# A change to a kernel

A Trainium2 kernel in raw Bass. Each change is traced through the code before it is run; then its result is given, and at the end why.

## The inputs

From the reference program:

~~~python
D_MODEL = 1024
BATCH = 1
SEQ = 256
DEPTH = 2
N_GMLP_GROUPS = 8
GMLP_GROUP_DIM = 64
GMLP_WIDTH = N_GMLP_GROUPS * GMLP_GROUP_DIM
CHUNK = 128
N_SB_HEADS = 8
SB_HEAD_DIM = 64
SB_WIDTH = N_SB_HEADS * SB_HEAD_DIM
SB_BLOCK = 128
EVEN_IN_WIDTH = 2 * GMLP_WIDTH + 3 * SB_WIDTH
EVEN_MIX_WIDTH = GMLP_WIDTH + SB_WIDTH
CONV_WIDTH = D_MODEL
CONV_K = 3
N_GROUPS = 4
EXPERTS_PER_GROUP = 8
N_EXPERTS = N_GROUPS * EXPERTS_PER_GROUP
EXPERT_TOP_K = 2
EXPERT_FF = 512
EPS = 1e-6
N_EVEN = (DEPTH + 1) // 2
N_ODD = DEPTH // 2
kernel_name = "hybrid_gmlp_stickbreak_shortconv_hmoe"
_drawn_inputs = setup_inputs
def setup_inputs(seed: int = 0) -> dict:
    key = jax.random.key(seed)
    ks = jax.random.split(key, 18)
    f32 = jnp.float32
    nrm = lambda k, shape, scale: jax.random.normal(k, shape, f32) * scale
    return {
        "x": jax.random.normal(ks[0], (BATCH, SEQ, D_MODEL), f32),
        "even_w_in": nrm(ks[1], (N_EVEN, D_MODEL, EVEN_IN_WIDTH), D_MODEL ** -0.5),
        "even_w_out": nrm(ks[2], (N_EVEN, EVEN_MIX_WIDTH, D_MODEL), EVEN_MIX_WIDTH ** -0.5),
        "gmlp_w_s": nrm(ks[3], (N_EVEN, N_GMLP_GROUPS, CHUNK, CHUNK), CHUNK ** -0.5),
        "gmlp_b_s": 1.0 + nrm(ks[4], (N_EVEN, N_GMLP_GROUPS, CHUNK), 0.1),
        "gmlp_v_gain": 1.0 + nrm(ks[5], (N_EVEN, N_GMLP_GROUPS, GMLP_GROUP_DIM), 0.05),
        "odd_w_in": nrm(ks[6], (N_ODD, D_MODEL, 3 * CONV_WIDTH), D_MODEL ** -0.5),
        "odd_conv_w": nrm(ks[7], (N_ODD, CONV_K, CONV_WIDTH), CONV_K ** -0.5),
        "odd_w_out": nrm(ks[8], (N_ODD, CONV_WIDTH, D_MODEL), CONV_WIDTH ** -0.5),
        "norm_mix": 1.0 + nrm(ks[9], (DEPTH, D_MODEL), 0.05),
        "norm_ffn": 1.0 + nrm(ks[10], (DEPTH, D_MODEL), 0.05),
        "router_group": nrm(ks[11], (DEPTH, D_MODEL, N_GROUPS), D_MODEL ** -0.5),
        "router_expert": nrm(ks[12], (DEPTH, N_GROUPS, D_MODEL, EXPERTS_PER_GROUP), D_MODEL ** -0.5),
        "w_gate": nrm(ks[13], (DEPTH, N_EXPERTS, D_MODEL, EXPERT_FF), D_MODEL ** -0.5),
        "w_up": nrm(ks[14], (DEPTH, N_EXPERTS, D_MODEL, EXPERT_FF), D_MODEL ** -0.5),
        "w_down": nrm(ks[15], (DEPTH, N_EXPERTS, EXPERT_FF, D_MODEL), EXPERT_FF ** -0.5),
        "norm_final": 1.0 + nrm(ks[16], (D_MODEL,), 0.05),
    }
def setup_inputs(seed=0):
    import zlib
    import numpy as np
    out = dict(_drawn_inputs(seed))
    spreads = {}
    factors = {}
    for name, (base, spread) in spreads.items():
        noise = np.random.default_rng([zlib.crc32(name.encode()), seed]).standard_normal(out[name].shape)
        drawn = base * np.exp(spread * noise) if base else spread * noise
        out[name] = __import__('jax').numpy.asarray(drawn.astype(out[name].dtype))
    for name, factor in factors.items():
        out[name] = (out[name] * factor).astype(out[name].dtype)
    return out
~~~

## The kernel

This version passes the check below. Parts that the changes do not touch are left out, as marked.

~~~python
from contextlib import ExitStack, contextmanager
import concourse.bass as bass
from concourse import mybir
F32 = mybir.dt.float32
F32R = mybir.dt.float32r
BF16 = mybir.dt.bfloat16
I32 = mybir.dt.int32
ALU = mybir.AluOpType
ACT = mybir.ActivationFunctionType
AX_X = mybir.AxisListType.X
P = 128
D = 1024
S = 256
TT = S // P
# ... lines 15 to 20 left out
NE = G * EG
FF = 512
CAP = 32
NP = P // CAP
# ... lines 25 to 27 left out
RANKS = 256
# ... lines 29 to 34 left out
TRI = 3
TURNS = NE // TRI
MAX_MORE = (S - 1) // CAP
MAX_TOTAL = 2 * S // CAP
# ... lines 39 to 88 left out
def trunk(nc, x_in, even_first, even_second, even_w_in, even_w_out, gmlp_w_s, gmlp_b_s, columns,
          odd_first, odd_w_in, odd_w_out, norm_gains, router, expert_weights_in, last_down, norm_final, out):
    with ExitStack() as ctx:
# ... lines 92 to 137 left out
        def temp(cols):
            at = used_m[0]
            used_m[0] += cols
            assert used_m[0] <= 3080
            return m[:, at:at + cols]
        xg = temp(TRI * K * CAP).rearrange("p (i k c) -> p i k c", i=TRI, k=K)
        last_hhT = xg[:, TRI - 1, 0:4, :].rearrange("p k c -> p (k c)")
        sel = temp(TT * TRI * CAP).rearrange("p (t c) -> p t c", t=TT)
# ... lines 146 to 168 left out
        below16, ones16, ident16, diag16 = (sb(n, P, BF16) for n in ("below16", "ones16", "ident16", "diag16"))
        chosen = sb("chosen", TT * NE, BF16)[:, :].rearrange("p (t e) -> p t e", t=TT)
        count = sb("count", S + 1)
# ... lines 172 to 183 left out
        rstd = sb("rstd", TT)
        ssv = sb("ssv", TT * NH)
        rsv = sb("rsv", TT * NH)
        pos = sb("pos", TT * (NE + 1))
        cw = sb("cw", TT * (NE + 1))
        extra = sb("extra", 2 * NE + 1, I32)
        psum = ctx.enter_context(nc.psum_tensor("psum", [P, 8, 512], F32))
        bank = [psum[:, i, :] for i in range(8)]
        score = [psum[:, 0, :], psum[:, 1, :], psum[:, 2:4, 0:S]]
        GU, YB, XB, BB = bank[4], bank[5], bank[6], bank[7]
# ... lines 194 to 209 left out
        dve_step, act_step = sem("dve_step"), sem("act_step")
# ... lines 211 to 240 left out
        chosen_ready, rank_ready, extra_ready = sem("chosen_ready"), sem("rank_ready"), sem("extra_ready")
        counts_ready = sem("counts_ready")
        sel_ready, gathered = sem("sel_ready"), sem("gathered")
# ... lines 244 to 247 left out
        xs = [{n: sem(f"x{n}{l}") for n in (
            "landed", "gate", "sel", "gathered", "raw", "xg", "gu", "silu", "h", "hhT", "turned", "evac", "y", "yy", "done")}
# ... lines 250 to 286 left out
        def further(eng):
            total = eng.value_load(extra[0:1, 2 * NE:2 * NE + 1], min_val=0, max_val=MAX_TOTAL)
            @contextmanager
            def each():
                with eng.Fori(0, NE) as e:
                    blocks = eng.value_load(extra[0:1, bass.ds(e, 1)], min_val=0, max_val=MAX_MORE)
                    before = eng.value_load(extra[0:1, bass.ds(e + NE, 1)], min_val=0, max_val=MAX_TOTAL)
# ... lines 294 to 304 left out
        def _(sp):
# ... lines 306 to 342 left out
            def whole(l, e, i, former):
                at = third(l, (i - 1) % TRI)
                sp.wait_ge(y_ready, after(l, former))
                sp.dma_start(ring[:, SLOT * 3 * at:SLOT * 3 * (at + 1)], expert_weights_in[l, e]).then_inc(whole_landed[at], 16)
# ... lines 347 to 431 left out
        def _(pool):
            steps = [0]
            def link(ins):
                steps[0] += 1
                ins.then_inc(pool_step, 1)
                pool.wait_ge(pool_step, steps[0])
            def ramp(t, base, step, chan, op, fill):
                link(pool.affine_select(out=t[:, :], in_=t[:, :], compare_op=op, fill=fill, base=base,
# ... lines 440 to 447 left out
            pool.memset(ones16[:, :], 1.0)
            link(pool.memset(cw[:, :], 0.0))
# ... lines 450 to 454 left out
            pool.tensor_copy(below16[:, :], below[:, :])
            pool.tensor_copy(ident16[:, :], ident[:, :])
            pool.tensor_copy(diag16[:, :], diag[:, :])
            pool.iota(count[:, :], [[1, S + 1]], base=0, channel_multiplier=0, allow_small_or_imprecise_dtypes=True)
            pool.memset(pos[:, :], 0.0)
            link(pool.iota(rank32[:, :], [[-1, NE]], base=NE, channel_multiplier=0,
# ... lines 461 to 464 left out
            for l in range(2):
                gain = gains[:, 2 * l + 1, :].unsqueeze(2)
                last = pool.tensor_tensor(rw[:, l], rw[:, l], gain.to_broadcast([P, K, G + NE]), ALU.mult)
            last.then_inc(router_ready, 1)
        @block.scalar
        def _(act):
            steps = [0]
            def link(ins):
                steps[0] += 1
                ins.then_inc(act_step, 1)
                act.wait_ge(act_step, steps[0])
# ... lines 476 to 497 left out
            def norm_even(n):
# ... lines 499 to 504 left out
                def turned_hi(j):
                    act.wait_ge(turned, j + 1)
                    for kk in range(2):
                        k = 2 * j + kk
                        last = act.activation(hT_hi[:, k, :], bank[4 + j][:, kk * S:(kk + 1) * S], ACT.Copy,
# ... lines 510 to 538 left out
            def norm_ffn_roots(l):
                def root(t):
                    link(act.activation(squares, x[:, t, :], ACT.Square, accum_out=ssq[:, t:t + 1]))
                    act.activation(ssq[:, t:t + 1], ssq[:, t:t + 1], ACT.Sqrt, bias=eps[:, 0:1],
                                   scale=1.0 / D).then_inc(std_ready, 1)
                def copy_turned(t):
                    act.wait_ge(x_turned, 4 * l + 2 * t + 1)
                    act.activation(xT[:, 0:HK, P * t:P * (t + 1)], bank[4 + 2 * t][:, :].rearrange("p (k q) -> p k q", k=HK),
# ... lines 547 to 555 left out
            def even():
# ... lines 557 to 570 left out
                def logs(g):
                    for i in (LATE, 0, 1):
                        act.wait_ge(clip_ready, 3 * g + (i + 1) % 3 + 1)
                        ins = act.activation(att[i], att[i], ACT.Exp)
                        if i != 1:
                            link(ins)
                    link(ins)
# ... lines 578 to 588 left out
                for t in range(TT):
                    act.wait_ge(v_ready, t + 1)
                    act.activation(v[:, t, :], bank[6 + t][:, :], ACT.Gelu, scale=rstd[:, t:t + 1]).then_inc(v_gelu, 1)
# ... lines 592 to 614 left out
                act.activation(mix_hi[0][:, 6:8, :], bank[4][:, :].rearrange("p (j t) -> p j t", j=2),
# ... lines 616 to 652 left out
            def moe(l):
                act.wait_ge(tops_ready, l + 1)
                for t in range(TT):
                    act.activation(gs[:, t, :], lg[:, t, :], ACT.Exp, bias=gneg[:, t:t + 1], scale=rstd[:, t:t + 1],
                                   accum_out=gsum[:, t:t + 1])
                    last = act.activation(ex[:, t, :], ml[:, t, 0:NE], ACT.Exp, bias=eneg[:, t:t + 1],
                                          scale=rstd[:, t:t + 1])
# ... lines 660 to 703 left out
            act.activation(fin[:, 1, :], fin[:, 1, :], ACT.Copy, scale=rstd[:, 1:2]).then_inc(final_ready, 1)
# ... lines 705 to 707 left out
        def _(dve):
            steps = [0]
            def link(ins):
                steps[0] += 1
                ins.then_inc(dve_step, 1)
                dve.wait_ge(dve_step, steps[0])
            def update(l):
                def add(t, c, out, count):
                    dve.wait_ge(out, count)
                    xt = x[:, t, 512 * c.start:512 * c.stop].rearrange("p (c d) -> p c d", d=512)
                    dve.tensor_tensor(xt, psum[:, 2 * t + c.start:2 * t + c.stop, :], xt, ALU.add).then_inc(x_new, 1)
                add(0, slice(0, 2), o_ready, (TT + 1) * l + 1)
                invert(l, 0)
                add(1, slice(0, 1), half_out, l + 1)
                add(1, slice(1, 2), o_ready, (TT + 1) * l + 2)
            def invert(l, t):
                dve.wait_ge(std_ready, TT * l + t + 1)
                dve.reciprocal(rstd[:, t:t + 1], ssq[:, t:t + 1]).then_inc(rstd_ready, 1)
# ... lines 726 to 731 left out
            def norm_even(n):
                L, l = (L_ODD, 1) if n else (L_EVEN, 0)
                def raw_lo(i):
                    dve.wait_ge(hi_made, i + 1)
                    for k in PIECES[i]:
                        last = dve.scalar_tensor_tensor(out=hT_lo[0][:, k, :], in0=x_raw[:, k, :], scalar=gains[:, 0, k:k + 1],
                                                        in1=hT_hi[:, k, :].bitcast(F32), op0=ALU.mult, op1=ALU.subtract)
                    last.then_inc(lo_made, 1)
                def turned_lo(j):
                    dve.wait_ge(hi_made, len(PIECES) + j + 1)
                    for kk in range(2):
                        k = 2 * j + kk
                        last = dve.scalar_tensor_tensor(out=hT_lo[l][:, k, :], in0=bank[4 + j][:, kk * S:(kk + 1) * S],
                                                        scalar=gains[:, n, k:k + 1], in1=hT_hi[:, k, :].bitcast(F32),
                                                        op0=ALU.mult, op1=ALU.subtract)
# ... lines 747 to 764 left out
                dve.reciprocal(rstd[:, :], ssq[:, :]).then_inc(norm_inv, 1)
                dve.wait_ge(norm_inv, l + 1)
                for t in range(TT):
                    dve.tensor_scalar(rdiag[:, t, :], ident[:, :], rstd[:, t:t + 1], -1.0,
                                      ALU.mult, ALU.mult).then_inc(norm_diag, 1)
            def take_scales(l):
                dve.wait_ge(scales_out, l + 1)
                dve.tensor_copy(token_scale[l], bank[(2, 6)[l]][:, 0:S]).then_inc(scales_ready, 1)
# ... lines 773 to 775 left out
            def copy_turned(l, t):
                dve.wait_ge(x_turned, 4 * l + 2 * t + 2)
                dve.tensor_copy(xT[:, HK:K, P * t:P * (t + 1)],
                                bank[5 + 2 * t][:, :].rearrange("p (k q) -> p k q", k=HK)).then_inc(xT_dve, 1)
            def even():
# ... lines 781 to 787 left out
                for j in range(2):
                    dve.wait_ge(q_ready, j + 1)
                    dve.scalar_tensor_tensor(out=qT[:, 2 * j:2 * j + 2, :], in0=bank[j][:, :].rearrange("p (j t) -> p j t", j=2),
                                             scalar=HD ** -0.5, in1=per_token(token_scale[0]),
                                             op0=ALU.mult, op1=ALU.mult).then_inc(q_taken, 1)
                lo(2)
                for j in range(2):
                    dve.wait_ge(k_ready, j + 1)
                    dve.tensor_tensor(kT[:, 2 * j:2 * j + 2, :], bank[6 + j][:, :].rearrange("p (j t) -> p j t", j=2),
                                      per_token(token_scale[0]), ALU.mult).then_inc(k_taken, 1)
# ... lines 798 to 813 left out
                for t in range(TT):
                    dve.wait_ge(vv_ready, t + 1)
                    dve.tensor_scalar(vv[:, t, :], bank[4 + t][:, :], rstd[:, t:t + 1], None, ALU.mult).then_inc(vv_taken, 1)
                lo(4)
                for t in range(TT):
                    dve.wait_ge(v_gelu, t + 1)
                    link(dve.tensor_tensor(vsq, v[:, t, :], v[:, t, :], ALU.mult))
                    ins = dve.tensor_reduce(ssv[:, NH * t:NH * (t + 1)], vsq.rearrange("p (g c) -> p g c", g=NH),
                                            AX_X, ALU.add)
                    ins.then_inc(ssv_ready, 1) if t == TT - 1 else link(ins)
                clip(1)
                dve.wait_ge(stdv_ready, 1)
                link(dve.reciprocal(rsv[:, :], ssv[:, :]))
                for t in range(TT):
                    vg = v[:, t, :].rearrange("p (g c) -> p g c", g=NH)
                    dve.tensor_tensor(vg, vg, rsv[:, NH * t:NH * (t + 1)].unsqueeze(2).to_broadcast([P, NH, HD]),
                                      ALU.mult).then_inc(vn_ready, 1)
                dve.wait_ge(av_ready, 1)
                dve.tensor_copy(att_out, bank[6][:, :].rearrange("p (j t) -> p j t", j=2)).then_inc(av_taken, 1)
                softplus(1)
                def scale_u(j):
                    dve.wait_ge(u_ready, j + 1)
                    dve.tensor_tensor(uT[:, 2 * j:2 * j + 2, :], bank[4 + j][:, :].rearrange("p (j t) -> p j t", j=2),
                                      per_token(token_scale[0]), ALU.mult).then_inc(u_scaled, 1)
                scale_u(0)
                dve.wait_ge(ws_loaded, 16)
                for j in range(2):
                    dve.tensor_tensor(ws[:, 4 * j:4 * j + 4, :], ws[:, 4 * j:4 * j + 4, :],
                                      upto[:, :].unsqueeze(1).to_broadcast([P, 4, P]), ALU.mult).then_inc(ws_ready, 1)
# ... lines 843 to 845 left out
                def gated(j):
                    if j % 2 == 0:
                        dve.wait_ge(gate_ready, j // 2 + 1)
                    g3 = bank[6 + j // 2][:, S * (j % 2):S * (j % 2 + 1)].rearrange("p (c t) -> p c t", c=2)
                    mixed = vsq[:, S * (j % 2):S * (j % 2 + 1)]
                    link(dve.scalar_tensor_tensor(out=mixed.rearrange("p (c t) -> p c t", c=2), in0=g3,
                                                  scalar=colsT[:, 24 + j:25 + j],
                                                  in1=bs[:, j, :].unsqueeze(1).to_broadcast([P, 2, P]),
                                                  op0=ALU.mult, op1=ALU.add))
                    dve.wait_ge(u_gelu, j // 2 + 1)
                    dve.tensor_tensor(uT[:, j, :], mixed, uT[:, j, :], ALU.mult).then_inc(gate_made, 1)
# ... lines 857 to 874 left out
                dve.tensor_tensor(mix_lo[0][:, 6:8, :], bank[4][:, :].rearrange("p (j t) -> p j t", j=2),
                                  mix_hi[0][:, 6:8, :].bitcast(F32), ALU.subtract).then_inc(even_lo, 1)
                lo(6)
            def odd():
# ... lines 879 to 882 left out
                def c_copy(s):
                    for j in range(2):
# ... lines 885 to 887 left out
                        dve.tensor_tensor(cbuf[:, 2 * j:2 * j + 2, :], bank[j][:, :].rearrange("p (j t) -> p j t", j=2),
                                          per_token(scale_squared), ALU.mult).then_inc(pc_taken, 1)
                def product(s):
                    for j in range(2):
                        dve.wait_ge(ph_ready, 2 * s + j + 1)
                        dve.wait_ge(pc_taken, 2 * s + j + 1)
                        dve.tensor_tensor(ybuf[:, 2 * j:2 * j + 2, PAD:], bank[2 + j][:, :].rearrange("p (j t) -> p j t", j=2),
                                          cbuf[:, 2 * j:2 * j + 2, :], ALU.mult).then_inc(y_made, 1)
                def conv(s):
                    dve.wait_ge(y_made, 2 * s + 2)
                    if s:
                        dve.wait_ge(mix_lo_made, 2)
                    for tap in range(CONV):
                        for j in range(4):
                            w = colsT[:, tap * K + 4 * s + j:tap * K + 4 * s + j + 1]
                            src = ybuf[:, j, tap:tap + S]
                            if tap == 0:
                                ins = dve.tensor_scalar(cv[:, j, :], src, w, None, ALU.mult)
                            else:
                                ins = dve.scalar_tensor_tensor(out=cv[:, j, :], in0=src, scalar=w, in1=cv[:, j, :],
                                                               op0=ALU.mult, op1=ALU.add)
                        link(ins)
                    for j in range(2):
                        ins = dve.tensor_tensor(cv[:, 2 * j:2 * j + 2, :], cv[:, 2 * j:2 * j + 2, :],
                                                per_token(token_scale[1]), ALU.mult)
                    link(ins)
                def gate(s):
                    for j in range(2):
                        dve.wait_ge(pb_ready, 2 * s + j + 1)
                        c2 = cv[:, 2 * j:2 * j + 2, :]
                        dve.tensor_tensor(c2, bank[4 + j][:, :].rearrange("p (j t) -> p j t", j=2), c2,
                                          ALU.mult).then_inc(mix_made, 1)
                def mixer_lo(s):
                    for j in range(2):
                        dve.wait_ge(mix_hi_made, 2 * s + j + 1)
                        rows2 = slice(4 * s + 2 * j, 4 * s + 2 * j + 2)
                        dve.tensor_tensor(mix_lo[1][:, rows2, :], cv[:, 2 * j:2 * j + 2, :], mix_hi[1][:, rows2, :].bitcast(F32),
                                          ALU.subtract).then_inc(mix_lo_made, 1)
                lo(1)
                take_scales(1)
                link(dve.tensor_tensor(scale_squared, token_scale[1], token_scale[1], ALU.mult))
                link(dve.memset(ybuf[:, :, 0:PAD], 0.0))
                c_copy(0)
                lo(2)
                product(0)
                lo(3)
                conv(0)
                gate(0)
                mixer_lo(0)
                lo(4)
                c_copy(1)
                lo(5)
                product(1)
                lo(6)
                conv(1)
                gate(1)
                mixer_lo(1)
                lo(7)
            def fillers():
                for lt in (ml[:, :, NE:], pair8[:, :, 2:]):
                    ins = dve.memset(lt, -4 * BIG)
                link(ins)
            def route(l):
                def token_route(t):
                    dve.wait_ge(logits_ready, TT * l + t + 1)
                    raw = bank[4 + t]
                    link(dve.tensor_reduce(gmax[:, t:t + 1], raw[:, 0:G], AX_X, ALU.max))
                    link(dve.scalar_tensor_tensor(out=gs[:, t, :], in0=raw[:, 0:G], scalar=gmax[:, t:t + 1],
                                                  in1=rank32[:, 0:G], op0=ALU.is_equal, op1=ALU.mult))
                    link(dve.tensor_reduce(gidx[:, t:t + 1], gs[:, t, :], AX_X, ALU.max))
                    link(dve.tensor_scalar(pen[:, t, :], rank32[:, 0:G], gidx[:, t:t + 1], -BIG,
                                           ALU.not_equal, ALU.mult))
                    link(dve.tensor_tensor(ml[:, t, 0:NE].rearrange("p (g e) -> p g e", g=G),
                                           raw[:, G:G + NE].rearrange("p (g e) -> p g e", g=G),
                                           pen[:, t, :].unsqueeze(2).to_broadcast([P, G, EG]), ALU.add))
                    link(dve.max(top8[:, t, :], ml[:, t, :]))
                    link(dve.tensor_copy(pair8[:, t, 0:2], top8[:, t, 0:2]))
                    link(dve.match_replace(mr[:, t, :], pair8[:, t, :], ml[:, t, :], -8 * BIG))
                    dve.tensor_scalar(chosen[:, t, :], mr[:, t, 0:NE], -6 * BIG, None, ALU.is_lt).then_inc(chosen_ready, 1)
# ... lines 967 to 981 stand in the diff
                link(dve.tensor_reduce(den, ex, AX_X, ALU.add))
                link(dve.tensor_tensor(den, den, gsum, ALU.mult))
                link(dve.reciprocal(den, den))
                link(dve.tensor_tensor(cw[:, :].rearrange("p (t e) -> p t e", t=TT)[:, :, 0:NE], ex,
                                       den.unsqueeze(2).to_broadcast([P, TT, NE]), ALU.mult))
            def over_capacity(l):
                limits = count[:, CAP:CAP * MAX_MORE + 1:CAP]
                counts = BB[:, 0:NE]
                dve.wait_ge(counts_ready, l + 1)
                link(dve.tensor_tensor(over, counts.unsqueeze(2).to_broadcast([P, NE, MAX_MORE]),
                                       limits.unsqueeze(1).to_broadcast([P, NE, MAX_MORE]), ALU.is_gt))
            def more_blocks(l):
                link(dve.tensor_reduce(more, over, AX_X, ALU.add))
                for buf in sums:
                    link(dve.memset(buf, 0.0))
                link(dve.tensor_copy(sums[0][:, HALO:], more))
                step, n = 1, 0
                while step < NE:
                    src, dst = sums[n % 2], sums[(n + 1) % 2]
                    link(dve.tensor_tensor(dst[:, HALO:], src[:, HALO:], src[:, HALO - step:HALO - step + NE], ALU.add))
                    step, n = 2 * step, n + 1
                total = sums[n % 2]
                link(dve.tensor_copy(extra[:, 0:NE], more))
                link(dve.tensor_tensor(extra[:, NE:2 * NE], total[:, HALO:], more, ALU.subtract))
                link(dve.tensor_copy(extra[:, 2 * NE:], total[:, HALO + NE - 1:]))
                dve.sem_inc(extra_ready, 1)
            def at(e, t):
# ... lines 1009 to 1018 stand in the diff
            def gain_gathered(l, i):
                return dve.tensor_tensor(xg[:, i, :, :], xg[:, i, :, :],
                                         gains[:, 2 * l + 1, :].unsqueeze(2).to_broadcast([P, K, CAP]), ALU.mult)
            def weigh(l, e):
                for t in range(TT):
                    c = at(e, t)
                    last = dve.tensor_scalar(wsel[:, t, :].rearrange("p (n c) -> p n c", n=NP),
                                             count[:, 1:CAP + 1].unsqueeze(1).to_broadcast([P, NP, CAP]),
                                             pos[:, bass.ds(c, 1)], cw[:, bass.ds(c, 1)], ALU.is_equal, ALU.mult)
                return last
            def gather(l, e, i):
                dve.wait_ge(gathered, after(l, e))
                turn_gathered(i).then_inc(xg_turned, 1)
                dve.wait_ge(xg_turned, after(l, e))
                gain_gathered(l, i).then_inc(xg_ready, 1)
            def expert(l, T, i, last=False):
                e = T * TRI + i
                if not last:
                    choose((i + 1) % TRI, count[:, 1:CAP + 1], e + 1).then_inc(sel_ready, 1)
                dve.wait_ge(gu_ready, after(l, e))
                dve.wait_ge(silu_ready, after(l, e))
                dve.tensor_tensor(hh, GU[:, FP:2 * FP], sg, ALU.mult).then_inc(h_ready, 1)
                dve.wait_ge(h_ready, after(l, e))
                turn_h(last_hhT if last else hhT).then_inc(hhT_ready, 1)
                if last:
                    dve.wait_ge(y_ready, after(l, e))
                    dve.tensor_copy(yy, YB[:, 0:DP]).then_inc(yy_ready, 1)
                else:
                    gather(l, e + 1, (i + 1) % TRI)
                    dve.wait_ge(cmb_turned, after(l, e))
                    weigh(l, e + 1).then_inc(wsel_ready, 1)
            def moe(l):
                update(l)
                for t in range(TT):
                    copy_turned(l, t)
# ... lines 1054 to 1060 stand in the diff
                weigh(l, 0).then_inc(wsel_ready, 1)
                for i in range(TRI):
                    expert(l, 0, i)
                    if i == 0:
                        more_blocks(l)
                for start, stop in ((1, MIDDLE), (MIDDLE, TURNS)):
                    with dve.Fori(start, stop) as b:
                        for i in range(TRI):
                            expert(l, b, i)
                    if start == 1:
                        more_experts(l)
                for e in range(TURNS * TRI, NE):
                    expert(l, e // TRI, e % TRI, last=e == NE - 1)
            def more_experts(l):
                X = xs[l]
                with further(dve) as each:
                    dve.wait_ge(wsel_ready, after(l, PAUSE + 1))
                    with each() as (e, r, n):
                        dve.wait_ge(X["done"], n)
                        ranks = count[:, bass.ds((r + 1) * CAP + 1, CAP)]
                        choose(SPARE_XG, ranks, e)
                        for t in range(TT):
                            c = at(e, t)
                            last = dve.tensor_scalar(wsel[:, t, :].rearrange("p (n c) -> p n c", n=NP),
                                                     ranks.unsqueeze(1).to_broadcast([P, NP, CAP]),
                                                     pos[:, bass.ds(c, 1)], cw[:, bass.ds(c, 1)], ALU.is_equal, ALU.mult)
                        last.then_inc(X["sel"], 1)
                        dve.wait_ge(X["gathered"], n)
                        turn_gathered(SPARE_XG).then_inc(X["raw"], 1)
                        dve.wait_ge(X["raw"], n)
                        gain_gathered(l, SPARE_XG).then_inc(X["xg"], 1)
                        dve.wait_ge(X["gu"], n)
                        dve.wait_ge(X["silu"], n)
                        dve.tensor_tensor(hh, GU[:, FP:2 * FP], sg, ALU.mult).then_inc(X["h"], 1)
                        dve.wait_ge(X["h"], n)
                        turn_h().then_inc(X["hhT"], 1)
                    dve.wait_ge(X["done"], each.total + 1)
                    weigh(l, PAUSE + 1).then_inc(X["sel"], 1)
                    dve.memset(yy, 0.0).then_inc(X["sel"], 1)
            norm_even(0)
            even()
            moe(0)
            norm_even(2)
            odd()
            moe(1)
            dve.wait_ge(o_ready, 2 * (TT + 1))
            wait_landed(dve, L_GAIN)
            gain = slot(L_GAIN)[:, 0:D].rearrange("p (c d) -> p c d", c=NP)
            for h in (1, 0):
                if h == 0:
                    dve.wait_ge(squared, 1)
                for t in range(TT):
                    last = dve.tensor_tensor(fin[:, t, :].rearrange("p (c d) -> p c d", c=NP)[:, 2 * h:2 * h + 2, :],
                                             psum[:, 2 * h:2 * h + 2, DP * t:DP * (t + 1)], gain[:, 2 * h:2 * h + 2, :], ALU.mult)
                last.then_inc(gained, 1)
            dve.wait_ge(squared, 2)
            dve.tensor_tensor(ssq[:, :], half_ssq[:, 0:2], half_ssq[:, 2:4], ALU.add).then_inc(ssq_ready, 1)
            dve.wait_ge(std_ready, 2 * TT + 1)
            dve.reciprocal(rstd[:, :], ssq[:, :]).then_inc(final_rstd, 1)
            dve.wait_ge(gained, 2)
            dve.wait_ge(final_rstd, 1)
            dve.tensor_scalar(fin[:, 0, :], fin[:, 0, :], rstd[:, 0:1], None, ALU.mult).then_inc(scaled, 1)
        @block.tensor
        def _(pe):
            def column_block(t, k):
                return x[:, t, :].rearrange("p (q k) -> p k q", k=K)[:, k, :]
            def turn_x_odd():
                def turn_x(j, t):
                    for kk in range(2):
                        last = pe.transpose(bank[4 + j][:, kk * S + t * P:kk * S + (t + 1) * P],
                                            column_block(t, 2 * j + kk), ident[:, :])
                    if t:
                        last.then_inc(turned, 1)
                keep_busy(5, BB)
                pe.wait_ge(x_ready, TT)
                pe.wait_ge(x_act, TT)
                for j in range(4):
                    for t in range(TT):
                        turn_x(j, t)
            def turn_new_x(t):
                for k in range(K):
                    last = pe.transpose(bank[4 + 2 * t + k // HK][:, P * (k % HK):P * (k % HK + 1)],
# ... lines 1143 to 1145 left out
            def put_x(t):
                for part in range(NP):
                    pe.matmul(bank[part][:, DP * t:DP * (t + 1)], ident[:, :], x[:, t, DP * part:DP * (part + 1)],
                              start=False, stop=False, skip_group_check=True)
            def keep_busy(times, to=bank[0]):
                for _ in range(times):
                    pe.matmul(to[:, 0:P], nones[:, :], nones[:, :], start=True, stop=True)
# ... lines 1153 to 1156 left out
            def channels(n, banks, ready, between=None):
# ... lines 1158 to 1160 left out
                def product(c, k, a, b):
                    return pe.matmul(bank[banks[c // 2]][:, (c % 2) * S:(c % 2 + 1) * S],
# ... lines 1163 to 1178 left out
                for part, ks in enumerate(pieces(n)):
                    if n in (L_EVEN, L_ODD):
# ... lines 1181 to 1183 left out
                        for (a, b), (made, count) in zip(PAIRS, ((None, 0), (lo_made, turned_part), (w_lo, split_count(n, part)))):
                            if made:
                                pe.wait_ge(made, count)
# ... lines 1187 to 1202 left out
            def tokens(n, banks, ready, between):
                w, h = halves(n, k=K), (hT_hi, hT_lo[0])
                for t in range(TT):
                    for k in range(K):
                        if t == 0 and k % HK == 0:
                            pe.wait_ge(w_lo, split_count(n, k // HK))
                        for a, b in PAIRS:
                            last = pe.matmul(bank[banks[t]][:, :], h[a][:, k, P * t:P * (t + 1)], w[b][:, k, :],
# ... lines 1211 to 1214 left out
            def project_out(n, l, wait_rows):
                mix = (mix_hi[l], mix_lo[l])
                for r in range(2):
# ... lines 1218 to 1222 left out
                    for j, t, c in order:
# ... lines 1224 to 1227 left out
                        for a, b in PAIRS:
                            last = pe.matmul(bank[2 * t + c][:, :], mix[a][:, 4 * r + j, P * t:P * (t + 1)],
# ... lines 1230 to 1236 left out
            def scales(l):
                pe.wait_ge(norm_diag, TT * (l + 1))
                for t in range(TT):
                    last = pe.matmul(bank[(2, 6)[l]][:, P * t:P * (t + 1)], nones[:, :], rdiag[:, t, :], start=True, stop=True)
                last.then_inc(scales_out, 1)
            def even():
# ... lines 1243 to 1249 left out
                def scores(h0):
                    for h in range(h0, h0 + 4, 2):
                        one_of_two = h % 4 // 2
                        for keys in range(2):
                            for r in range(2):
# ... lines 1255 to 1257 left out
                                pe.matmul(bank[2 * keys + r][:, n * one_of_two:n * (one_of_two + 1)],
                                          kT[rows64, c, lo:lo + P], qT[rows64, c, lo:S],
                                          start=one_of_two == 0, stop=False, skip_group_check=True)
                    for keys in range(2):
                        for r in range(2):
                            n = S - P * keys
                            diagonals = bank[2 * keys + r][:, 0:2 * n].rearrange("p (b t) -> p b t", b=2)[:, :, 0:P]
# ... lines 1265 to 1267 left out
                def suffixes(g):
                    for r in range(2):
                        pe.wait_ge(sp_ready, 3 * g + r + 2)
                        pe.matmul(bank[r][:, :], nlin[:, :], att[r], start=False, stop=False, skip_group_check=True)
                    pe.wait_ge(low_lo_made, g + 1)
                    for r in range(2):
                        for half in (low_hi, low_lo):
                            two = half[:, S * r:S * (r + 1)]
                            later = bank[r][:, :].rearrange("p (b t) -> p b t", b=2)[:, :, P:S]
# ... lines 1277 to 1279 left out
                    for half in (low_hi, low_lo):
                        for r in range(2):
                            last = pe.matmul(bank[2 + r][:, 0:S], nlin_r[:, :], half[:, S * r:S * (r + 1)], start=False,
                                             stop=half is low_lo, skip_group_check=True)
                    last.then_inc(s_ready, 1)
                def values(h0, b):
                    pe.wait_ge(a_ready, 3 * (h0 // 4 + 1))
                    for h in range(h0, h0 + 4, 2):
                        for keys in range(2):
                            for one in (h, h + 1):
# ... lines 1290 to 1292 left out
                                o = bank[b][HD * (one % 2):HD * (one % 2 + 1), S * (h % 4 // 2):S * (h % 4 // 2 + 1)]
# ... lines 1294 to 1313 left out
                for j in range(4):
                    for c in range(2):
                        for g in (2 * j, 2 * j + 1):
                            last = pe.matmul(bank[6 + j // 2][HD * (g % 2):HD * (g % 2 + 1),
# ... lines 1318 to 1340 left out
            def gate_up(w_of, block_of, lo):
                for k in range(K):
                    for part in range(NP):
                        last = pe.matmul(GU[CAP * part:CAP * (part + 1), lo:lo + FP], block_of(k),
                                         w_of(k)[:, FP * part:FP * (part + 1)], start=k == 0, stop=k == K - 1)
                return last
            def down(w, h=hhT, wait_part=None):
                for f in range(NP):
                    if wait_part:
                        wait_part(f)
                    for part in range(NP):
                        last = pe.matmul(YB[CAP * part:CAP * (part + 1), 0:DP], h[:, CAP * f:CAP * (f + 1)],
                                         w[:, f, DP * part:DP * (part + 1)], start=f == 0, stop=f == NP - 1)
                return last
            def scatter(first=False):
                for t in range(TT):
                    for part in range(NP):
                        r = slice(CAP * part, CAP * (part + 1))
                        last = pe.matmul(bank[part][:, DP * t:DP * (t + 1)], cmb[r, P * t:P * (t + 1)], yy[r, :],
# ... lines 1360 to 1364 left out
                return last
            def gather(i):
                for t in range(TT):
                    for part in range(NP):
                        last = pe.matmul(XB[CAP * part:CAP * (part + 1), 0:DP], sel[:, t, CAP * i:CAP * (i + 1)],
                                         x[:, t, DP * part:DP * (part + 1)], start=t == 0, stop=t == TT - 1)
                return last
            def scatter_result(l, e, first=False):
                pe.wait_ge(yy_ready, after(l, e))
                pe.wait_ge(cmb_ready, after(l, e))
                return scatter(first)
            def gate_and_up(l, e, wait_weights, w_of, i):
                pe.wait_ge(xg_ready, after(l, e))
                for mat, used in enumerate((gate_used, gu_ready)):
                    wait_weights(mat)
                    gate_up(w_of(mat), lambda k: xg[:, i, k, :], FP * mat).then_inc(used, 1)
            def combine(l, e):
                if not isinstance(e, int) or e:
                    scatter_result(l, e - 1, first=isinstance(e, int) and e == 1)
                pe.wait_ge(wsel_ready, after(l, e))
                turn_wsel().then_inc(cmb_turned, 1)
            def gather_next(l, e, i):
                pe.wait_ge(sel_ready, after(l, e + 1))
                gather((i + 1) % TRI).then_inc(gathered, 1)
            def expert(l, e, i, wait_weights, w_of, w_down):
                gate_and_up(l, e, wait_weights, w_of, i)
                combine(l, e)
                gather_next(l, e, i)
                pe.wait_ge(hhT_ready, after(l, e))
                wait_weights(2)
                down(w_down).then_inc(y_ready, 1)
            def first_expert(l, e):
                n = entry(l, e)
                expert(l, e, e, lambda mat: wait_landed(pe, n + mat), lambda mat: lambda k: wide(n + mat)[:, k, :],
                       tall(n + 2))
            def early_expert(l):
                halves = [[w.rearrange("p (k f) -> p k f", k=HK) for w in early[l][mat]] for mat in range(2)]
                def wait_weights(mat):
                    if mat < 2:
                        pe.wait_ge(early_landed[mat], (32, 64)[mat] * (l + 1))
                    else:
                        pe.wait_ge(spare_landed, 16 * (l + 1))
                expert(l, EARLY, EARLY, wait_weights, lambda mat: lambda k: halves[mat][k // HK][:, k % HK, :], spare)
            def apart_expert(l, T, i):
                n = entry(l, TRI + i)
                def wait_weights(mat):
                    pe.wait_ge(landed[place(n + mat)], (T + (single_count(n + mat) - 1)) * 16)
                expert(l, T * TRI + i, i, wait_weights, lambda mat: lambda k: wide(n + mat)[:, k, :], tall(n + 2))
            def whole_expert(l, T, i):
                n = entry(l, FINE + i)
                def wait_weights(mat):
                    if mat == 0:
                        pe.wait_ge(whole_landed[place(n) // 3], (T + (whole_count(l, FINE + i) - ROLLED)) * 16)
                expert(l, T * TRI + i, i, wait_weights, lambda mat: lambda k: wide(n + mat)[:, k, :], tall(n + 2))
            def last_experts(l):
                e, f = LAST_TWO
                n, z = entry(l, e), entry(l, f)
                gate_and_up(l, e, lambda mat: wait_landed(pe, n + mat), lambda mat: lambda k: wide(n + mat)[:, k, :], e % TRI)
                combine(l, e)
                gather_next(l, e, e % TRI)
                pe.wait_ge(hhT_ready, after(l, e))
                gate_and_up(l, f, lambda mat: wait_landed(pe, z + mat), lambda mat: lambda k: wide(z + mat)[:, k, :], f % TRI)
                keep_busy(9, XB)
                wait_landed(pe, n + 2)
                down(tall(n + 2)).then_inc(y_ready, 1)
                combine(l, f)
                pe.wait_ge(hhT_ready, after(l, f))
                down(tall(z + 2), last_hhT, lambda part: pe.wait_ge(quarter_landed[part], 16 * (l + 2))).then_inc(y_ready, 1)
            def moe(l):
                pe.wait_ge(x_new, 3 * l + 1)
                turn_new_x(0)
                pe.wait_ge(x_new, 3 * l + 3)
                turn_new_x(1)
                pe.wait_ge(router_ready, 1)
                for t in range(TT):
                    pe.wait_ge(xT_act, TT * l + t + 1)
                    pe.wait_ge(xT_dve, TT * l + t + 1)
                    for k in range(K):
# ... lines 1443 to 1452 stand in the diff
                    last = pe.matmul(BB[:, 0:NE], ones16[:, :], chosen[:, t, :], start=t == 0, stop=t == TT - 1)
                last.then_inc(counts_ready, 1)
                keep_busy(2)
                pe.wait_ge(sel_ready, after(l, 0))
                gather(0).then_inc(gathered, 1)
                keep_busy(3)
                for e in range(TRI):
                    if e == EARLY:
                        early_expert(l)
                    else:
                        first_expert(l, e)
                with pe.Fori(1, ROLLED) as T:
                    for i in range(TRI):
                        apart_expert(l, T, i)
                with pe.Fori(ROLLED, MIDDLE) as T:
                    for i in range(TRI):
                        whole_expert(l, T, i)
                for t in range(TT):
                    put_x(t)
                more_experts(l)
                with pe.Fori(MIDDLE, TURNS) as T:
                    for i in range(TRI):
                        whole_expert(l, T, i)
                last_experts(l)
                scatter_result(l, NE - 1).then_inc(o_ready, 1)
            def more_experts(l):
                X = xs[l]
                pe.wait_ge(extra_ready, l + 1)
                with further(pe) as each:
                    xw, xt = xb.rearrange("p (k f) -> p k f", k=K), xb.rearrange("p (j d) -> p j d", j=4)
                    scatter_result(l, PAUSE).then_inc(X["done"], 1)
                    with each() as (e, r, n):
                        pe.wait_ge(X["sel"], n)
                        gather(SPARE_XG).then_inc(X["gathered"], 1)
                        pe.wait_ge(X["xg"], n)
                        for mat in range(2):
                            pe.wait_ge(X["landed"], n * 48 - 16 * (2 - mat))
                            gate_up(lambda k: xw[:, k, :], lambda k: xg[:, SPARE_XG, k, :], FP * mat).then_inc(X[("gate", "gu")[mat]], 1)
                        turn_wsel().then_inc(X["turned"], 1)
                        pe.wait_ge(X["evac"], n)
                        pe.wait_ge(X["hhT"], n)
                        pe.wait_ge(X["landed"], n * 48)
                        down(xt).then_inc(X["y"], 1)
                        pe.wait_ge(X["yy"], n)
                        scatter().then_inc(X["done"], 1)
                    pe.wait_ge(X["sel"], each.total + 2)
            pe.wait_ge(nones_ready, 1)
            keep_busy(9)
            even()
            moe(0)
            turn_x_odd()
            odd()
            moe(1)
def kernel(**inputs):
    import numpy as np
    import concourse.bacc as bacc
    from concourse.bass_utils import run_bass_kernel_spmd
    given = {name: np.asarray(a) for name, a in inputs.items()}
    def column_blocks(w):
        return w.reshape(P, K, -1, 512).transpose(2, 0, 1, 3)
    def row_blocks(w):
        return w.reshape(-1, 4, P, D).transpose(0, 2, 1, 3)
    def by_partition(rows):
        return rows.reshape(len(rows), P, -1).transpose(1, 0, 2)
    taps = given["odd_conv_w"][0].reshape(CONV * K, P).T
    v_gains = given["gmlp_v_gain"][0].reshape(4, P).T
    router_expert = given["router_expert"].transpose(0, 2, 1, 3).reshape(2, D, NE)
    even_in, odd_in = column_blocks(given["even_w_in"][0]), column_blocks(given["odd_w_in"][0])
    def in_pieces(block, cuts):
        return np.concatenate([block[:, ks.start:ks.stop].ravel() for ks in cuts])
    laid_out = {
        "x": given["x"],
        "even_first": in_pieces(np.concatenate([given["x"][0].T.reshape(P, K, S), even_in[2]], axis=2), OPENING),
        "even_second": in_pieces(even_in[3], QUARTERS),
        "even_w_in": even_in,
        "even_w_out": row_blocks(given["even_w_out"][0]),
        "gmlp_w_s": given["gmlp_w_s"][0].transpose(2, 0, 1),
        "gmlp_b_s": given["gmlp_b_s"],
        "columns": np.concatenate([taps, v_gains], axis=1),
        "odd_first": in_pieces(odd_in[2], QUARTERS),
# ... lines 1533 to 1549 left out
~~~

## The check

Each version is built for the chip and then run in the instruction-level simulator with its race detector on. The run must end, and the outputs must be finite and agree with the reference within bounds. A version can fail by a data race, a semaphore race, a deadlock, NaN or inf, wrong values, a read of memory that it has not written, or a refusal by the build. The simulator fills memory that was never written with NaN and refuses most reads of bytes that still belong to an earlier tile.

## Change 1, to the kernel above

~~~diff
--- before.py
+++ after.py
@@ -967,15 +967,18 @@
                 for t in range(TT):
                     token_route(t)
                 dve.wait_ge(rstd_ready, TT * (l + 1))
+                dve.wait_ge(chosen_ready, TT * (l + 1))
+                for t in range(TT):
+                    dve.wait_ge(rank_ready, TT * l + t + 1)
+                    link(dve.scalar_tensor_tensor(out=pos[:, (NE + 1) * t:(NE + 1) * t + NE],
+                                                  in0=XB[:, RANKS + NE * t:RANKS + NE * (t + 1)],
+                                                  scalar=1.0, in1=chosen[:, t, :], op0=ALU.add, op1=ALU.mult))
+                    last = choose_half(0, t, count[:, 1:CAP + 1], 0)
+                last.then_inc(sel_ready, 1)
                 dve.tensor_copy(lg, psum[:, 4:4 + TT, 0:G])
                 dve.scalar_tensor_tensor(out=gneg, in0=gmax, scalar=-1.0, in1=rstd[:, :], op0=ALU.mult, op1=ALU.mult)
                 dve.scalar_tensor_tensor(out=eneg, in0=top8[:, :, 0:1].rearrange("p t o -> p (t o)"), scalar=-1.0,
                                          in1=rstd[:, :], op0=ALU.mult, op1=ALU.mult).then_inc(tops_ready, 1)
-                pos3 = pos[:, :].rearrange("p (t e) -> p t e", t=TT)[:, :, 0:NE]
-                dve.wait_ge(chosen_ready, TT * (l + 1))
-                dve.wait_ge(rank_ready, l + 1)
-                link(dve.scalar_tensor_tensor(out=pos3, in0=XB[:, RANKS:RANKS + TT * NE].rearrange("p (t e) -> p t e", t=TT),
-                                              scalar=1.0, in1=chosen, op0=ALU.add, op1=ALU.mult))
             def expert_weights(l):
                 dve.wait_ge(exps_ready, l + 1)
                 link(dve.tensor_tensor(ex, ex, chosen, ALU.mult))
@@ -1009,10 +1012,12 @@
                 return (e + t * (NE + 1))
             def turn_h(to=hhT):
                 return dve.transpose(to.rearrange("p (j c) -> p j c", j=NP), hh.rearrange("p (q j) -> p j q", j=NP))
+            def choose_half(i, t, ranks, e):
+                return dve.tensor_scalar(sel[:, t, CAP * i:CAP * (i + 1)], ranks, pos[:, bass.ds(at(e, t), 1)],
+                                         rstd[:, t:t + 1], ALU.is_equal, ALU.mult)
             def choose(i, ranks, e):
                 for t in range(TT):
-                    last = dve.tensor_scalar(sel[:, t, CAP * i:CAP * (i + 1)], ranks, pos[:, bass.ds(at(e, t), 1)],
-                                             rstd[:, t:t + 1], ALU.is_equal, ALU.mult)
+                    last = choose_half(i, t, ranks, e)
                 return last
             def turn_gathered(i):
                 return dve.transpose(xg[:, i, :, :], XB[:, 0:DP].rearrange("p (q k) -> p k q", k=K))
@@ -1054,7 +1059,6 @@
                 invert(l, 1)
                 fillers()
                 route(l)
-                choose(0, count[:, 1:CAP + 1], 0).then_inc(sel_ready, 1)
                 gather(l, 0, 0)
                 expert_weights(l)
                 over_capacity(l)
@@ -1443,10 +1447,12 @@
                         last = pe.matmul(bank[4 + t][:, 0:G + NE], xT[:, k, P * t:P * (t + 1)], rw[:, l, k, :],
                                          start=k == 0, stop=k == K - 1)
                     last.then_inc(logits_ready, 1)
-                keep_busy(6)
+                keep_busy(1)
+                ranks = XB[:, RANKS:RANKS + TT * NE]
+                pe.wait_ge(chosen_ready, TT * l + 1)
+                pe.matmul(ranks[:, 0:NE], below16[:, :], chosen[:, 0, :], start=True, stop=True).then_inc(rank_ready, 1)
+                keep_busy(5)
                 pe.wait_ge(chosen_ready, TT * (l + 1))
-                ranks = XB[:, RANKS:RANKS + TT * NE]
-                pe.matmul(ranks[:, 0:NE], below16[:, :], chosen[:, 0, :], start=True, stop=True)
                 pe.matmul(ranks[:, NE:2 * NE], ones16[:, :], chosen[:, 0, :], start=True, stop=False)
                 pe.matmul(ranks[:, NE:2 * NE], below16[:, :], chosen[:, 1, :], start=False, stop=True).then_inc(rank_ready, 1)
                 for t in range(TT):
~~~

### Trace

1. Hunks in order.
 - `route`, DVE: the single position instruction becomes two, one per token tile, each after `rank_ready` at `TT*l+t+1`. Each reads 32 columns of `XB` (bank 6), writes 32 columns of `pos`, and is followed by `choose_half(0, t, …)` into `sel`. `sel_ready` is now raised here, ahead of the `lg` copy, `gneg` and `eneg`.
 - `choose_half` is split out of `choose`.
 - `moe`, DVE: the separate `choose(0, …)` with its `sel_ready` increment goes.
 - `moe`, PE: `keep_busy(6)` becomes `keep_busy(1)`, the rank matmul of tile 0 with its own `rank_ready` increment, then `keep_busy(5)`, the wait for both chosen tiles, and the rank matmuls of tile 1 with a second increment.

2. Counts of `rank_ready`. Layer 0: the PE raises it to 1 after tile 0 and to 2 after tile 1; the DVE waits for 1 and 2. Layer 1: 3 and 4 against `2*1+0+1 = 3` and 4. Only matmuls of the one PE queue raise it in the printed code, and matmuls complete in program order, so each value has one meaning. The counts close.

3. Counts of `chosen_ready`. `token_route(0)` raises it to `2l+1`, `token_route(1)` to `2l+2`. The PE's new wait for `TT*l+1` is met by tile 0 and covers exactly what the first matmul reads, `chosen[:, 0, :]`. The DVE may still be writing `chosen[:, 1, :]`, which is other columns. In layer 1 `chosen` is rewritten only after the DVE passed `counts_ready` of layer 0, which follows the last printed PE read of it. Closed.

4. Can the two engines wait on each other? The DVE's waits in order are `chosen_ready` 2l+2, raised by its own instructions already issued, then `rank_ready` 2l+1 and 2l+2. The PE needs only `chosen_ready` for both rank groups. `sel_ready` comes after the second, and the PE waits for it only after `counts_ready`. ACT waits for `tops_ready`, which comes later than before, but neither the rank matmuls nor `gather(0)` waits on ACT's exponentials. No cycle.

5. Shapes and legality. Tile 0: `pos[:, 0:32]`, `XB[:, 256:288]`, `chosen[:, 0, :]`, all `[128, 32]`. Tile 1: `pos[:, 33:65]`, `XB[:, 288:320]`, `chosen[:, 1, :]`. One PSUM input, the other in SBUF, output in SBUF: the Trainium skill's PSUM page allows at most one tensor input from PSUM on VectorE. `choose_half` reads `pos` at column `0 + t*33`, so 0 and 33, just written.

6. Is `pos` complete when `choose_half` reads it? The position instruction is in `link(…)`, which increments `dve_step` and waits for it. `rstd` was waited for by `dve.wait_ge(rstd_ready, TT * (l + 1))`. The helper is a closure looked up when `route` is called, after its definition. Closed.

7. `sel_ready` counts. `choose(0, …)` raised it once per layer at this point; `last.then_inc(sel_ready, 1)` after the loop raises it once, with `last` from t = 1. Tile 0's half lies before it on a strict FIFO engine, and a link intervenes. The PE's `gather(0)` wait at `after(l, 0)` keeps its count. `sel` slot 0 lies on bytes of `xT`, last read by the logit matmuls whose `logits_ready` the DVE has already passed. Closed.

8. The moved `lg` copy reads banks 4 and 5. Can the PE write those earlier now? `gather(0)` writes XB, and `GU` waits for `xg_ready`, raised in `gather(l, 0, 0)` after `route`. `gneg` and `eneg` read `gmax`, `top8` and `rstd`, all linked or waited for. Closed.

9. First write of XB by ranks, now earlier. Bank 6 held the transposed tile 1, read by ACT in `copy_turned(1)`. The router loop waits `xT_act` at `TT*l+2` before the logits of tile 1, so that read is finished before the rank matmul. Closed. `keep_busy` goes to bank 0, read by `update`; the PE has waited for `x_new` at `3*l+3`. Closed.

10. The accumulation bits. Tile 1's `start=True` matmul clears bits over bank 6 in all four quadrants, including tile 0's columns. Tile 0's sum is a finished single matmul, and only bits are cleared, not data. The values stay right.

11. Is the DVE's read of tile 0 ordered against the PE's writes of tile 1? Both are in bank 6. DVE: `dve.wait_ge(chosen_ready, TT * (l + 1))`, then `rank_ready` at 2l+1, then reading `XB[:, 256:288]` on 128 partitions. PE: rank matmul 0, `keep_busy(5)`, `pe.wait_ge(chosen_ready, TT * (l + 1))`, then two matmuls writing `XB[:, 288:320]` on 128 partitions. Once `chosen_ready` is 2l+2 the PE may write and, the first rank being long finished, the DVE may read. Nothing makes the PE wait for the DVE's tile 0 read, and nothing makes the DVE wait for the PE's second write before it: `rank_ready` at 2l+2 is waited for only on the next trip.

12. Do disjoint columns excuse it? The skill's PSUM page says a TensorE write and a VectorE read on one bank and 32-partition quadrant collide whichever addresses they touch, and that the hardware does not arbitrate but raises an error. All four quadrants are shared here. In the version before, the read waited for the only `rank_ready` increment, placed on the last rank matmul, so the bank was quiet.

13. Is there time that separates them? With `chosen_ready` at 2l+1, the PE issues the first rank while the DVE runs the nine instructions of `token_route(1)`. Five short `keep_busy` matmuls end well inside that chain, so the PE is waiting at `chosen_ready` 2l+2, the same event that releases the DVE. The two start almost together, so the overlap is the expected schedule, and it recurs in layer 1.

14. Weighing. The counts, shapes, values and `sel` handoff hold. The fault is the tile 0 read of bank 6 beside the tile 1 rank matmuls, unordered and nearly simultaneous, first met in layer 0. The forecast is a PSUM bank conflict reported as a data race; the remaining doubt is whether the checker objects when the columns are disjoint.

Verdict before the run: it fails with a data race (chance of passing: 20 in 100).

### Result

The version failed with a data race.

~~~text
PsumBankConflict: PSUM bank conflict (core 0): DVE READ(psum) and the earlier PE WRITE(psum) both use PSUM bank 6, partitions 0-31, and nothing orders them: the earlier instruction is PE instruction #608 and engine DVE is only synchronized with PE instructions through #601.
Prior Instruction I-3172 :  PE Matmult out=[dt.float32@psum_set+3360:[[4096, 128], [1, 32]]] in=[dt.bfloat16@chosen_set+32:[[64, 128], [1, 32]], dt.bfloat16@below16_set:[[128, 128], [1, 128]]] start_tensor_calc=False stop_tensor_calc=True tile_size=(128, 128) tile_position=(0, 0)  update:S[rank_ready]++1
Current Instruction I-1415 : DVE TensorScalarPtr wait:S[rank_ready]>=1 out=[dt.float32@pos_set:[[66, 128], [1, 32]]] in=[dt.float32@psum_set+3328:[[4096, 128], [1, 32]], 1, dt.bfloat16@chosen_set:[[64, 128], [1, 32]]] op0=AluOpType.add reverse0=False op1=AluOpType.mult reverse1=False apply_transpose=False is_tensor_scalar_addr=False is_scalar_tensor_tensor=True is_tensor_tensor_scan=False negate_second_output=False  update:S[dve_step]++1
~~~

## Trying a fix

Step 11 found this: DVE I-1415, released at rank_ready 1, reads `XB` in bank 6 while PE #608 writes tile 1's ranks there; DVE is synchronized only through #601. Tile 0 needs another bank; `GU` is idle after `token_route(0)`, and its columns from RANKS stay unused.

~~~diff
--- before.py
+++ after.py
@@ -972,5 +972,5 @@
                     dve.wait_ge(rank_ready, TT * l + t + 1)
                     link(dve.scalar_tensor_tensor(out=pos[:, (NE + 1) * t:(NE + 1) * t + NE],
-                                                  in0=XB[:, RANKS + NE * t:RANKS + NE * (t + 1)],
+                                                  in0=(GU, XB)[t][:, RANKS + NE * t:RANKS + NE * (t + 1)],
                                                   scalar=1.0, in1=chosen[:, t, :], op0=ALU.add, op1=ALU.mult))
                     last = choose_half(0, t, count[:, 1:CAP + 1], 0)
@@ -1451,5 +1451,5 @@
                 ranks = XB[:, RANKS:RANKS + TT * NE]
                 pe.wait_ge(chosen_ready, TT * l + 1)
-                pe.matmul(ranks[:, 0:NE], below16[:, :], chosen[:, 0, :], start=True, stop=True).then_inc(rank_ready, 1)
+                pe.matmul(GU[:, RANKS:RANKS + NE], below16[:, :], chosen[:, 0, :], start=True, stop=True).then_inc(rank_ready, 1)
                 keep_busy(5)
                 pe.wait_ge(chosen_ready, TT * (l + 1))
~~~

Tile 0's ranks go to bank 4 after `chosen_ready` shows the linked logit reads of `token_route(0)` done; `token_route(1)` reads bank 5. Bank 4 is next written behind `xg_ready`. Tile 1 keeps bank 6, read after the last rank matmul. Counts are unchanged. Clearing bank 4's bits leaves the logits for the `lg` copy intact. The remaining risk is a left-out access to bank 4, which looks unlikely. Chance of passing: 90 in 100.

The patched version passed the check.

The run confirms that tile 0's ranks in bank 4 no longer meet the tile 1 matmuls; the patched version was not run on a chip. The patch cures the fault without added order and keeps the early positions. "Its columns from RANKS stay unused" is false: `copy_turned(0)` on ACT reads all of bank 4 earlier, as `bank[4 + 2 * t][:, :]`, and `turn_x_odd` writes all of it after `moe(0)`. `GU` is not idle after `token_route(0)` either: the `lg` copy reads its first `G` columns, but on DVE, after the position reads and before the gate matmuls that wait for `xg_ready`. That no left-out line disturbs bank 4 in between was a guess, as the forecast says.

## Why change 1 failed

The rule is on the Trainium skill's PSUM page: two engines may not use one bank and quadrant at the same time, even in disjoint columns. Before the change, the only `rank_ready` increment sat on the last rank matmul, so the read came after every rank matmul into the bank.

A chip would be exposed as well: the page measures `PSUM_COLLISION` with wrong data for overlapping accesses. This version was not run on one.

The trace in hindsight. The forecast was right, and by the real cause. Step 11 decided it, with step 12 supplying the rule for disjoint columns. The result settles the doubt left in step 14: the checker does object to disjoint columns of one bank. Step 13's near-simultaneous start is an estimate that the message does not time; it shows only that nothing orders the pair. The failing run stopped in layer 0, so the recurrence in layer 1 was not seen; the patched version passed both layers.

To carry over. When one PSUM result with a single completion wait is split into parts that are consumed early, check whether the matmuls of the later part write a bank and quadrant that another engine may still be reading, even in other columns, with nothing that orders the two.
